# Ordering of the indirect scatter-add DMAs into the DRAM gate table: automatic serialisation replaced by a no-dependency group and explicit edges

A Trainium2 kernel in Tile, reviewed for correctness before it was run.

## The reference

~~~python
import math
import jax
import jax.numpy as jnp
from jax import lax
import numpy as np
D_MODEL = 1024
BATCH = 1
SEQ = 512
DEPTH = 1
N_HEADS_DIL = 6
N_HEADS_MOBA = 6
N_HEADS_MEM = 4
N_HEADS_MIX = N_HEADS_DIL + N_HEADS_MOBA + N_HEADS_MEM
HEAD_DIM = D_MODEL // N_HEADS_MIX
W_DIL = N_HEADS_DIL * HEAD_DIM
W_MOBA = N_HEADS_MOBA * HEAD_DIM
W_MEM = N_HEADS_MEM * HEAD_DIM
MIX_WIDTH = W_DIL + W_MOBA + W_MEM
IN_WIDTH = 3 * W_DIL + 3 * W_MOBA + W_MEM
DIL_CONFIGS = ((128, 1), (512, 4), (2048, 16))
BAND_BLOCK = 128
MOBA_BLOCK = 256
MOBA_TOPK = 3
MOBA_QBLOCK = 128
MEM_LEN = 256
PEER_HEADS = 8
PEER_NKEYS = 128
PEER_EXPERTS = PEER_NKEYS * PEER_NKEYS
PEER_TOPK = 16
PEER_DKEY = 256
PEER_CHUNK = 128
RMS_EPS = 1e-6
NEG_INF = -1e30
kernel_name = 'hymba_style_dilated_moba_mem_peer_layer'
def rms_norm(a, g):
    af = a.astype(jnp.float32)
    y = af * lax.rsqrt(jnp.mean(af * af, axis=-1, keepdims=True) + RMS_EPS)
    return (y * g.astype(jnp.float32)).astype(a.dtype)
def split_heads(a, n_heads):
    b, s, _ = a.shape
    return a.reshape(b, s, n_heads, HEAD_DIM).transpose(0, 2, 1, 3)
def merge_heads(a):
    b, h, s, dh = a.shape
    return a.transpose(0, 2, 1, 3).reshape(b, s, h * dh)
def alibi_slopes(n):
    return jnp.exp2(-8.0 * jnp.arange(1, n + 1, dtype=jnp.float32) / n)
def dilated_branch(q, k, v, slopes, window, dilation):
    B, H, S, Dh = q.shape
    L = S // dilation
    n_blk = -(-L // BAND_BLOCK)
    Lp = n_blk * BAND_BLOCK
    reach = window // dilation
    def split(a):
        a = a.reshape(B, H, L, dilation, Dh).transpose(0, 1, 3, 2, 4)
        a = jnp.pad(a, ((0, 0), (0, 0), (0, 0), (0, Lp - L), (0, 0)))
        return a.reshape(B, H, dilation, n_blk, BAND_BLOCK, Dh)
    def with_prev(a):
        prev = jnp.pad(a, ((0, 0), (0, 0), (0, 0), (1, 0), (0, 0), (0, 0)))[:, :, :, :-1]
        return jnp.concatenate([prev, a], axis=4)
    qb = split(q)
    kc = with_prev(split(k))
    vc = with_prev(split(v))
    s = jnp.einsum('bhrnqd,bhrnkd->bhrnqk', qb, kc).astype(jnp.float32) * (1.0 / math.sqrt(Dh))
    ql = jnp.arange(BAND_BLOCK)[:, None]
    kl = jnp.arange(2 * BAND_BLOCK)[None, :]
    delta = BAND_BLOCK + ql - kl
    blk = jnp.arange(n_blk)[:, None, None]
    valid = (delta >= 0) & (delta <= reach) & (blk * BAND_BLOCK - BAND_BLOCK + kl[None] >= 0)
    bias = -slopes[:, None, None, None, None] * (delta * dilation).astype(jnp.float32)
    s = jnp.where(valid, s + bias, NEG_INF)
    m = jnp.max(s, axis=-1, keepdims=True)
    p = jnp.exp(s - m)
    den = jnp.sum(p, axis=-1, keepdims=True)
    lse = m[..., 0] + jnp.log(den[..., 0])
    o = jnp.einsum('bhrnqk,bhrnkd->bhrnqd', p.astype(v.dtype), vc) / den.astype(v.dtype)
    def merge(a):
        tail = a.shape[5:]
        a = a.reshape((B, H, dilation, Lp) + tail)[:, :, :, :L]
        a = jnp.moveaxis(a, 2, 3)
        return a.reshape((B, H, S) + tail)
    return merge(o), merge(lse)
def dilated_mixture(q, k, v, slopes):
    outs, lses = [], []
    for window, dilation in DIL_CONFIGS:
        o, l = dilated_branch(q, k, v, slopes, window, dilation)
        outs.append(o)
        lses.append(l)
    wts = jax.nn.softmax(jnp.stack(lses, axis=0), axis=0).astype(q.dtype)
    return jnp.einsum('cbhs,cbhsd->bhsd', wts, jnp.stack(outs, axis=0))
def moba_attention(q, k, v, slopes):
    B, H, S, Dh = q.shape
    n_blk = -(-S // MOBA_BLOCK)
    Sp = n_blk * MOBA_BLOCK
    pad = ((0, 0), (0, 0), (0, Sp - S), (0, 0))
    kb = jnp.pad(k, pad).reshape(B, H, n_blk, MOBA_BLOCK, Dh)
    vb = jnp.pad(v, pad).reshape(B, H, n_blk, MOBA_BLOCK, Dh)
    k_mean = jnp.mean(kb.astype(jnp.float32), axis=3).astype(k.dtype)
    gate = jnp.einsum('bhsd,bhnd->bhsn', q, k_mean).astype(jnp.float32)
    n_past = jnp.arange(S) // MOBA_BLOCK
    past = jnp.arange(n_blk)[None, :] < n_past[:, None]
    gate = jnp.where(past, gate, NEG_INF)
    k_sel = min(MOBA_TOPK, n_blk)
    _, sel = lax.top_k(gate, k_sel)
    n_qb = S // MOBA_QBLOCK
    qq = q.reshape(B, H, n_qb, MOBA_QBLOCK, Dh).transpose(0, 2, 1, 3, 4).reshape(B * n_qb, H, MOBA_QBLOCK, Dh)
    ss = sel.reshape(B, H, n_qb, MOBA_QBLOCK, k_sel).transpose(0, 2, 1, 3, 4).reshape(B * n_qb, H, MOBA_QBLOCK, k_sel)
    b_ids = jnp.repeat(jnp.arange(B, dtype=jnp.int32), n_qb)
    n_ids = jnp.tile(jnp.arange(n_qb, dtype=jnp.int32), B)
    head = jnp.arange(H)[:, None, None]
    scale = 1.0 / math.sqrt(Dh)
    n_sel_keys = k_sel * MOBA_BLOCK
    def step(args):
        q_blk, sel_blk, b, n = args
        kb_b = lax.dynamic_index_in_dim(kb, b, axis=0, keepdims=False)
        vb_b = lax.dynamic_index_in_dim(vb, b, axis=0, keepdims=False)
        t_q = n * MOBA_QBLOCK + jnp.arange(MOBA_QBLOCK)
        k_g = kb_b[head, sel_blk]
        v_g = vb_b[head, sel_blk]
        s_sel = jnp.einsum('hqd,hqjkd->hqjk', q_blk, k_g).astype(jnp.float32) * scale
        s_pos = sel_blk[..., None] * MOBA_BLOCK + jnp.arange(MOBA_BLOCK)
        ok = jnp.arange(k_sel)[None, :] < (t_q // MOBA_BLOCK)[:, None]
        dist_sel = (t_q[None, :, None, None] - s_pos).astype(jnp.float32)
        s_sel = jnp.where(ok[None, :, :, None], s_sel - slopes[:, None, None, None] * dist_sel, NEG_INF)
        own = (n * MOBA_QBLOCK) // MOBA_BLOCK
        k_own = lax.dynamic_index_in_dim(kb_b, own, axis=1, keepdims=False)
        v_own = lax.dynamic_index_in_dim(vb_b, own, axis=1, keepdims=False)
        o_pos = own * MOBA_BLOCK + jnp.arange(MOBA_BLOCK)
        dist_own = t_q[:, None] - o_pos[None, :]
        s_own = jnp.einsum('hqd,hkd->hqk', q_blk, k_own).astype(jnp.float32) * scale
        s_own = jnp.where(dist_own >= 0, s_own - slopes[:, None, None] * dist_own.astype(jnp.float32), NEG_INF)
        s_all = jnp.concatenate([s_sel.reshape(H, MOBA_QBLOCK, n_sel_keys), s_own], axis=-1)
        p = jax.nn.softmax(s_all, axis=-1).astype(v.dtype)
        p_sel = p[..., :n_sel_keys].reshape(H, MOBA_QBLOCK, k_sel, MOBA_BLOCK)
        p_own = p[..., n_sel_keys:]
        return (jnp.einsum('hqjk,hqjkd->hqd', p_sel, v_g)
                + jnp.einsum('hqk,hkd->hqd', p_own, v_own))
    out = lax.map(step, (qq, ss, b_ids, n_ids))
    return out.reshape(B, n_qb, H, MOBA_QBLOCK, Dh).transpose(0, 2, 1, 3, 4).reshape(B, H, S, Dh)
def memory_attention(q, k, v):
    s = jnp.einsum('bhsd,bhmd->bhsm', q, k).astype(jnp.float32) * (1.0 / math.sqrt(q.shape[-1]))
    p = jax.nn.softmax(s, axis=-1).astype(v.dtype)
    return jnp.einsum('bhsm,bhmd->bhsd', p, v)
def peer_ffn(h, w_q, sub1, sub2, u, v):
    B, S, D = h.shape
    half = PEER_DKEY // 2
    qry = (h @ w_q).reshape(B, S, PEER_HEADS, PEER_DKEY)
    s1 = jnp.einsum('bshd,hkd->bshk', qry[..., :half], sub1).astype(jnp.float32)
    s2 = jnp.einsum('bshd,hkd->bshk', qry[..., half:], sub2).astype(jnp.float32)
    v1, i1 = lax.top_k(s1, PEER_TOPK)
    v2, i2 = lax.top_k(s2, PEER_TOPK)
    cand = (v1[..., :, None] + v2[..., None, :]).reshape(B, S, PEER_HEADS, PEER_TOPK * PEER_TOPK)
    cand_idx = (i1[..., :, None] * PEER_NKEYS + i2[..., None, :]).reshape(B, S, PEER_HEADS, PEER_TOPK * PEER_TOPK)
    top_s, pos = lax.top_k(cand, PEER_TOPK)
    expert = jnp.take_along_axis(cand_idx, pos, axis=-1)
    gate = jax.nn.softmax(top_s, axis=-1)
    T = B * S
    E = PEER_HEADS * PEER_TOPK
    n_chunk = T // PEER_CHUNK
    hx = h.reshape(n_chunk, PEER_CHUNK, D)
    ex = expert.reshape(n_chunk, PEER_CHUNK, E)
    gx = gate.reshape(n_chunk, PEER_CHUNK, E).astype(h.dtype)
    def step(args):
        x_c, e_c, g_c = args
        a = jnp.einsum('cd,ced->ce', x_c, u[e_c])
        w = jax.nn.gelu(a.astype(jnp.float32), approximate=False).astype(x_c.dtype) * g_c
        return jnp.einsum('ce,ced->cd', w, v[e_c])
    return lax.map(step, (hx, ex, gx)).reshape(B, S, D)
def hybrid_layer(x, mem, g_mix, w_in, qg_dil, kg_dil, qg_moba, kg_moba, qg_mem, kg_mem, g_memtok, w_mem_kv,
                 og_dil, og_moba, og_mem, w_out, g_ffn, w_peer_q, sub1, sub2, peer_u, peer_v):
    slopes = alibi_slopes(N_HEADS_DIL + N_HEADS_MOBA)
    sl_dil, sl_moba = slopes[0::2], slopes[1::2]
    hn = rms_norm(x, g_mix)
    proj = hn @ w_in
    cuts = [W_DIL, 2 * W_DIL, 3 * W_DIL, 3 * W_DIL + W_MOBA, 3 * W_DIL + 2 * W_MOBA, 3 * W_DIL + 3 * W_MOBA]
    q_d, k_d, v_d, q_b, k_b, v_b, q_m = jnp.split(proj, cuts, axis=-1)
    q_d = rms_norm(split_heads(q_d, N_HEADS_DIL), qg_dil)
    k_d = rms_norm(split_heads(k_d, N_HEADS_DIL), kg_dil)
    o_dil = dilated_mixture(q_d, k_d, split_heads(v_d, N_HEADS_DIL), sl_dil)
    q_b = rms_norm(split_heads(q_b, N_HEADS_MOBA), qg_moba)
    k_b = rms_norm(split_heads(k_b, N_HEADS_MOBA), kg_moba)
    o_moba = moba_attention(q_b, k_b, split_heads(v_b, N_HEADS_MOBA), sl_moba)
    kv = rms_norm(mem, g_memtok) @ w_mem_kv
    k_m, v_m = jnp.split(kv, 2, axis=-1)
    q_m = rms_norm(split_heads(q_m, N_HEADS_MEM), qg_mem)
    k_m = rms_norm(split_heads(k_m, N_HEADS_MEM), kg_mem)
    o_mem = memory_attention(q_m, k_m, split_heads(v_m, N_HEADS_MEM))
    y = jnp.concatenate([rms_norm(merge_heads(o_dil), og_dil),
                         rms_norm(merge_heads(o_moba), og_moba),
                         rms_norm(merge_heads(o_mem), og_mem)], axis=-1) @ w_out
    x = x + y
    x = x + peer_ffn(rms_norm(x, g_ffn), w_peer_q, sub1, sub2, peer_u, peer_v)
    return x
def setup_inputs(seed: int = 0) -> dict:
    key = jax.random.key(seed)
    ks = jax.random.split(key, 24)
    def nrm(k, shape, scale):
        return jax.random.normal(k, shape, jnp.float32) * scale
    def gain(k, n):
        return 1.0 + 0.02 * jax.random.normal(k, (DEPTH, n), jnp.float32)
    return {
        'x': nrm(ks[0], (BATCH, SEQ, D_MODEL), 1.0),
        'mem': nrm(ks[1], (BATCH, MEM_LEN, D_MODEL), 1.0),
        'g_mix': gain(ks[2], D_MODEL),
        'w_in': nrm(ks[3], (DEPTH, D_MODEL, IN_WIDTH), D_MODEL ** -0.5),
        'qg_dil': gain(ks[4], HEAD_DIM),
        'kg_dil': gain(ks[5], HEAD_DIM),
        'qg_moba': gain(ks[6], HEAD_DIM),
        'kg_moba': gain(ks[7], HEAD_DIM),
        'qg_mem': gain(ks[8], HEAD_DIM),
        'kg_mem': gain(ks[9], HEAD_DIM),
        'g_memtok': gain(ks[10], D_MODEL),
        'w_mem_kv': nrm(ks[11], (DEPTH, D_MODEL, 2 * W_MEM), D_MODEL ** -0.5),
        'og_dil': gain(ks[12], W_DIL),
        'og_moba': gain(ks[13], W_MOBA),
        'og_mem': gain(ks[14], W_MEM),
        'w_out': nrm(ks[15], (DEPTH, MIX_WIDTH, D_MODEL), MIX_WIDTH ** -0.5),
        'g_ffn': gain(ks[16], D_MODEL),
        'w_peer_q': nrm(ks[17], (DEPTH, D_MODEL, PEER_HEADS * PEER_DKEY), D_MODEL ** -0.5),
        'peer_subkeys_1': nrm(ks[18], (DEPTH, PEER_HEADS, PEER_NKEYS, PEER_DKEY // 2), (PEER_DKEY // 2) ** -0.5),
        'peer_subkeys_2': nrm(ks[19], (DEPTH, PEER_HEADS, PEER_NKEYS, PEER_DKEY // 2), (PEER_DKEY // 2) ** -0.5),
        'peer_u': nrm(ks[20], (DEPTH, PEER_EXPERTS, D_MODEL), D_MODEL ** -0.5),
        'peer_v': nrm(ks[21], (DEPTH, PEER_EXPERTS, D_MODEL), PEER_HEADS ** -0.5),
    }
def reference(x, mem, g_mix, w_in, qg_dil, kg_dil, qg_moba, kg_moba, qg_mem, kg_mem, g_memtok, w_mem_kv,
              og_dil, og_moba, og_mem, w_out, g_ffn, w_peer_q, peer_subkeys_1, peer_subkeys_2, peer_u, peer_v):
    h = x
    for layer in range(DEPTH):
        h = hybrid_layer(h, mem, g_mix[layer], w_in[layer], qg_dil[layer], kg_dil[layer], qg_moba[layer],
                         kg_moba[layer], qg_mem[layer], kg_mem[layer], g_memtok[layer], w_mem_kv[layer],
                         og_dil[layer], og_moba[layer], og_mem[layer], w_out[layer], g_ffn[layer],
                         w_peer_q[layer], peer_subkeys_1[layer], peer_subkeys_2[layer], peer_u[layer],
                         peer_v[layer])
    return h
_drawn_inputs = setup_inputs
def setup_inputs(seed=0):
    import zlib
    import numpy as np
    out = dict(_drawn_inputs(seed))
    spreads = {}
    factors = {'qg_dil': 4.972,
     'kg_dil': 4.667,
     'qg_moba': 3.966,
     'kg_moba': 4.3,
     'qg_mem': 4.263,
     'kg_mem': 3.915,
     'g_memtok': 3.308,
     'og_dil': 14.389,
     'og_moba': 14.006,
     'og_mem': 17.158,
     'g_ffn': 11.228}
    for name, (base, spread) in spreads.items():
        noise = np.random.default_rng([zlib.crc32(name.encode()), seed]).standard_normal(out[name].shape)
        drawn = base * np.exp(spread * noise) if base else spread * noise
        out[name] = jnp.asarray(drawn.astype(out[name].dtype))
    for name, factor in factors.items():
        out[name] = (out[name] * factor).astype(out[name].dtype)
    return out
~~~

## The kernel before

This version passed the check below.

~~~python
import math
from contextlib import ExitStack
import numpy as np
import concourse.bass as bass
import concourse.tile as tile
from concourse import mybir
from concourse.masks import make_identity
from concourse._compat import with_exitstack
F32 = mybir.dt.float32
F32R = mybir.dt.float32r
BF16 = mybir.dt.bfloat16
I32 = mybir.dt.int32
U32 = mybir.dt.uint32
AF = mybir.ActivationFunctionType
ALU = mybir.AluOpType
AX = mybir.AxisListType
PSUM = bass.MemoryType.PSUM
DRAM = bass.MemoryType.DRAM
P = 128
S = 512
NT = S // P
D = 1024
KD = D // P
HD = 64
NPAIR = 14
NM = 256
NK = 128
PH = 8
TK = 16
NSLOT = PH * TK
EPS = 1e-6
GC = 0
DC = [c for c in range(NT) if c != GC]
NSP = 104
LEAD = 2
NB = 4
BANKS = dict(s=4, t=2, o=2)
CYC = "stosstos"
WB = 4
SCB = 4
RH = 4
GR = 1.0
TD = P * len(DC)
GROUPS = ((0, 1, 2), (3, 4, 5), (6, 7))
NCAND = 50
CAND = [(a, TK // (a + 1)) for a in range(8)]
@with_exitstack
def layer_kernel(ctx, tc, x, xT, memT, mem, w_in, w_kv, w_out, w_q, cols, qk_gain, g_bc, subT, bias_tab,
                 uT, u, v, out):
    nc = tc.nc
    V, A, G, T, DMA = nc.vector, nc.scalar, nc.gpsimd, nc.tensor, nc.sync
    def tile_pool(**kw):
        return tc.tile_pool(reuse_waits="tile", **kw)
    top = ctx.enter_context(tc.tile_pool(name="top", bufs=1))
    dram = ctx.enter_context(tc.tile_pool(name="dram", bufs=1, space=DRAM))
    st = ctx.enter_context(tile_pool(name="st", bufs=8))
    xd = [dram.tile([P, D], F32, name=f"xd{c}") for c in range(NT)]
    gd = dram.tile([NK, P, TD], F32, name="gd")
    ad = [dram.tile([P, TD], F32, name=f"ad{b}") for b in range(NSP)]
    ident = top.tile([P, P], F32, name="ident")
    make_identity(nc, ident)
    half = top.tile([P, 32], F32, name="half")
    G.memset(half, -0.5)
    iota = top.tile([P, NK], F32, name="iota")
    G.iota(iota, pattern=[[1, NK]], base=0, channel_multiplier=0, allow_small_or_imprecise_dtypes=True)
    cs = top.tile([P, 4 * KD], F32, name="cs")
    DMA.dma_start(cs, cols)
    gq = top.tile([P, 6], F32, name="gq")
    DMA.dma_start(gq, qk_gain)
    gprod = top.tile([P, 3], F32, name="gprod")
    V.tensor_mul(gprod, gq[:, 0:3], gq[:, 3:6])
    def split(hi, lo, src, e_lo=None):
        A.activation(hi, src, AF.Copy)
        return (e_lo or V).tensor_sub(lo, src, hi.bitcast(F32))
    def split_gain(hi, lo, src, g):
        A.activation(hi, src, AF.Copy, scale=g)
        V.scalar_tensor_tensor(lo, src, g, hi.bitcast(F32), ALU.mult, ALU.subtract)
    def mm3(o, a, b, start, stop):
        (ah, al), (bh, bl) = a, b
        T.matmul(o, ah, bh, start=start, stop=False)
        T.matmul(o, ah, bl, start=False, stop=False)
        T.matmul(o, al, bh, start=False, stop=stop)
    def inv_root(dst, ssum, n, width):
        t = st.tile([P, width], F32, tag="ir", name="ir")
        V.tensor_scalar(t, ssum, 1.0 / n, EPS, ALU.mult, ALU.add)
        G.tensor_tensor(dst, t, half[:, :width], ALU.pow)
    def row_rstd(src, name):
        junk = st.tile([P, D], BF16, tag="junk", name="junk", bufs=2)
        ss = st.tile([P, 1], F32, tag="ss", name="ss")
        A.activation(junk, src, AF.Square, accum_out=ss)
        r = top.tile([P, 1], F32, name=name)
        inv_root(r, ss, D, 1)
        return r
    pps = ctx.enter_context(tile_pool(name="pps", bufs=1, space=PSUM))
    turn = [0]
    def bank(tag=None):
        if tag is None:
            tag = CYC[turn[0] % len(CYC)]
            turn[0] += 1
        return pps.tile([P, S], F32, tag=tag, name=tag, bufs=BANKS[tag])
    def quarters(t):
        return t.rearrange("p (a b) -> p a b", b=P)
    at_scope = ctx.enter_context(ExitStack())
    at = at_scope.enter_context(tile_pool(name="attn", bufs=1))
    qT = at.tile([P, 8, S], F32, name="qT")
    kT = at.tile([P, 12, S], F32, name="kT")
    kmT = at.tile([P, 4, NM], F32, name="kmT")
    vt = at.tile([P, NT, 12, P], F32, name="vt")
    vm = at.tile([P, 2, 4, P], F32, name="vm")
    tab0 = at.tile([P, 3, S], F32, name="tab0")
    for t in (kmT, vm, kT, vt):
        G.memset(t, 0.0)
    with tile_pool(name="proj", bufs=1) as pj:
        later = []
        def stream_rstd(src, n, name):
            r = []
            for c in range(n):
                t = pj.tile([P, D], F32, tag="xs", name="xs", bufs=2)
                DMA.dma_start(t, src[c * P:(c + 1) * P, :])
                r.append(row_rstd(t, f"{name}{c}"))
            return r
        def load_T(src, n, gcol, name):
            hi = pj.tile([P, KD, n], F32R, name=name + "h")
            lo = pj.tile([P, KD, n], F32R, name=name + "l")
            def step(k):
                raw = pj.tile([P, n], F32, tag=name + "r", name=name + "r", bufs=3)
                DMA.dma_start(raw, src[k * P:(k + 1) * P, :])
                split_gain(hi[:, k, :], lo[:, k, :], raw, cs[:, gcol * KD + k:gcol * KD + k + 1])
            return (hi, lo), step
        def gemm_block(wsrc, aT, nchunk, done, a_step=None):
            raws = []
            for j in range(2):
                raw = pj.tile([P, 4, 512], F32, tag="wraw", name="wraw", bufs=3)
                for i in range(4 if a_step else 1):
                    if a_step:
                        a_step(4 * j + i)
                    sl = slice(i, i + 1) if a_step else slice(0, 4)
                    DMA.dma_start(raw[:, sl, :], wsrc[:, 4 * j + sl.start:4 * j + sl.stop, :])
                raws.append(raw)
            if a_step:
                if nchunk == NT:
                    rx.extend(stream_rstd(x, NT, "rx"))
                else:
                    rm.extend(stream_rstd(mem, 2, "rm"))
            acc = [bank() for _ in range(nchunk)]
            for k in range(KD):
                if k == 4:
                    for f in later:
                        f()
                    later.clear()
                hi = pj.tile([P, 512], F32R, tag="whi", name="whi", bufs=4)
                lo = pj.tile([P, 512], F32R, tag="wlo", name="wlo", bufs=4)
                split(hi, lo, raws[k // 4][:, k % 4, :])
                for c in range(nchunk):
                    mm3(acc[c], [t[:, k, c * P:(c + 1) * P] for t in aT], (hi, lo), k == 0, k == KD - 1)
            for c in range(nchunk):
                done(c, acc[c])
        def heads_raw(src, rstd, nh, c):
            w = nh * HD
            raw = pj.tile([P, 512], F32, tag="hraw", name="hraw", bufs=4)
            if c % 2:
                A.activation(raw[:, :w], src, AF.Copy, scale=rstd)
            else:
                V.tensor_scalar(raw[:, :w], src, rstd, None, ALU.mult)
            return raw
        def heads_norm(raw, nh):
            w = nh * HD
            sq = pj.tile([P, 512], F32, tag="hsq", name="hsq", bufs=2)
            A.activation(sq[:, :w], raw[:, :w], AF.Square)
            ss = st.tile([P, 8], F32, tag="hss", name="hss")
            V.tensor_reduce(ss[:, :nh], sq[:, :w].rearrange("p (h d) -> p h d", d=HD), AX.X, ALU.add)
            f = st.tile([P, 8], F32, tag="hf", name="hf")
            inv_root(f[:, :nh], ss[:, :nh], HD, nh)
            rv = raw[:, :w].rearrange("p (h d) -> p h d", d=HD)
            V.tensor_mul(rv, rv, f[:, :nh, None].to_broadcast([P, nh, HD]))
        def transposed(raw, npair):
            ps = quarters(bank())
            for i in range(npair):
                T.transpose(ps[:, i, :], raw[:, i * P:(i + 1) * P], ident)
            return ps
        def put_k(ps, dst):
            V.tensor_copy(dst[0:64, 0::2, :], ps[0:64])
            A.activation(dst[64:128, 1::2, :], ps[64:128], AF.Copy)
        def put_v(src, dst, rstd):
            s_ = src.rearrange("p (j i d) -> p j i d", i=2, d=HD)
            V.tensor_scalar(dst[:, 0::2, 0:HD], s_[:, :, 0, :], rstd, None, ALU.mult)
            A.activation(dst[:, 1::2, HD:P], s_[:, :, 1, :], AF.Copy, scale=rstd)
        xT_s, x_step = load_T(xT, S, 0, "xt")
        memT_s, mem_step = load_T(memT, NM, 1, "mt")
        rm, rx = [], []
        def mem_done(c, acc):
            raw = heads_raw(acc[:, 0:256], rm[c], 4, c)
            put_v(acc[:, 256:512], vm[:, c], rm[c])
            heads_norm(raw, 4)
            later.append(lambda: put_k(transposed(raw, 2)[:, 0:2, :], kmT[:, :, c * P:(c + 1) * P]))
        def blk_done(b):
            def done(c, acc):
                if b == 4:
                    put_v(acc, vt[:, c, 4:12], rx[c])
                    return
                nh = 8 if b < 3 else 4
                raw = heads_raw(acc[:, :nh * HD], rx[c], nh, c)
                if b == 3:
                    put_v(acc[:, 256:512], vt[:, c, 0:4], rx[c])
                heads_norm(raw, nh)
                t = slice(c * P, (c + 1) * P)
                def finish():
                    ps = transposed(raw, nh // 2)
                    if b < 2:
                        V.tensor_scalar(qT[:, 3 * b:3 * b + 3, t], ps[:, 0:3, :], gprod[:, b:b + 1], None, ALU.mult)
                        put_k(ps[:, 3:4, :], kT[:, 6 * b:6 * b + 2, t])
                    elif b == 2:
                        put_k(ps[:, 0:2, :], kT[:, 2:6, t])
                        put_k(ps[:, 2:4, :], kT[:, 8:12, t])
                    else:
                        V.tensor_scalar(qT[:, 6:8, t], ps[:, 0:2, :], gprod[:, 2:3], None, ALU.mult)
                later.append(finish)
            return done
        for b in range(5):
            if b == 2:
                DMA.dma_start(tab0, bias_tab[0:3].rearrange("h p u -> p h u"))
            gemm_block(w_in[b], xT_s, NT, blk_done(b), None if b else x_step)
            if b == 0:
                gemm_block(w_kv[0], memT_s, 2, mem_done, mem_step)
        for f in later:
            f()
    peer = ctx.enter_context(tile_pool(name="peer", bufs=1, side="right"))
    hg = peer.tile([P, D], F32, name="hg")
    ga = [peer.tile([P, D], F32, name=f"ga{i}") for i in range(2)]
    av = peer.tile([P, NSLOT], F32, name="av")
    gate_g = peer.tile([P, NSLOT], F32, name="gate_g")
    gw = peer.tile([P, NSLOT], F32, name="gw")
    exp_g = peer.tile([P, NSLOT], I32, name="exp_g")
    tv = [[peer.tile([P, PH, TK], F32, name=f"tv{c}{i}") for i in range(2)] for c in range(NT)]
    ti = [[peer.tile([P, PH, TK], U32, name=f"ti{c}{i}") for i in range(2)] for c in range(NT)]
    def attention(chunks, yT, rg, name):
        base, W = chunks[0] * P, len(chunks) * P
        n_evac = 0
        last = chunks[-1]
        with tile_pool(name=f"sm{name}", bufs=2) as sm:
            TW = (last + 1) * P
            nkm = max(TW, NM)
            tab = sm.tile([P, 9, TW], F32, name="tab", bufs=1)
            for i in range(3):
                DMA.dma_start(tab[:, 3 * i:3 * i + 3, :],
                              bias_tab[3 * i + 3:3 * i + 6, :, S - TW:S].rearrange("h p u -> p h u"))
            ones = sm.tile([P, P], F32, name="ones", bufs=1)
            V.memset(ones, 1.0)
            zero = ga[1]
            V.memset(zero, 0.0)
            cells = gd.rearrange("b p t -> (b p t)").rearrange("(p r w) -> p r w", p=P, w=D)
            for r in range(0, NK * TD // D, 8):
                DMA.dma_start(cells[:, r:r + 8, :], zero[:, None, :].to_broadcast([P, 8, D]))
            sqs = []
            for pair in range(8):
                o_ps = bank("o")
                pTs = []
                for i in range(2):
                    h = 2 * pair + i
                    pT = sm.tile([P, max(last + 1, 2), W], F32, tag="pT", name="pT")
                    pTs.append(pT)
                    for c in chunks:
                        tq = slice(c * P, (c + 1) * P)
                        to = slice(c * P - base, (c + 1) * P - base)
                        nk = (c + 1) * P if h < 12 else NM
                        s_ps = bank("s")
                        T.matmul(s_ps[:, :nk], qT[:, pair, tq], kT[:, h, 0:nk] if h < 12 else kmT[:, h - 12, :],
                                 start=True, stop=True)
                        p = sm.tile([P, nkm], F32, tag="p", name="p", bufs=3)
                        m, nm, den = (st.tile([P, 1], F32, tag=n_, name=n_) for n_ in ("m", "nm", "den"))
                        if h < 12:
                            sb = sm.tile([P, TW], F32, tag="sb", name="sb", bufs=3)
                            V.tensor_tensor_reduce(sb[:, :nk], s_ps[:, :nk], (tab0[:, h, TW - nk:TW] if h < 3 else tab[:, h - 3, TW - nk:TW]), 0.125, -3e38,
                                                   ALU.add, ALU.max, m)
                            V.tensor_scalar(nm, m, -1.0, None, ALU.mult)
                            A.activation(p[:, :nk], sb[:, :nk], AF.Exp, bias=nm, accum_out=den)
                        else:
                            V.tensor_reduce(m, s_ps[:, :nk], AX.X, ALU.max)
                            V.tensor_scalar(nm, m, -0.125, None, ALU.mult)
                            A.activation(p[:, :nk], s_ps[:, :nk], AF.Exp, bias=nm, scale=0.125, accum_out=den)
                        V.reciprocal(den, den)
                        V.tensor_scalar(p[:, :nk], p[:, :nk], den, None, ALU.mult)
                        t_ps = quarters(bank("t"))
                        nb = nk // P
                        for kb in range(nb):
                            T.transpose(t_ps[:, kb, :], p[:, kb * P:(kb + 1) * P], ident)
                        if n_evac % 3 != 2:
                            A.activation(pT[:, 0:nb, to], t_ps[:, 0:nb, :], AF.Copy)
                        else:
                            V.tensor_copy(pT[:, 0:nb, to], t_ps[:, 0:nb, :])
                        n_evac += 1
                mms = []
                for i in range(2):
                    h = 2 * pair + i
                    for kb in range(last + 1 if h < 12 else 2):
                        q0 = max(kb * P - base, 0) if h < 12 else 0
                        mms.append((vt[:, kb, h, :] if h < 12 else vm[:, kb, h - 12, :], pTs[i][:, kb, q0:W], q0))
                for n_, (l, r, q0) in enumerate(mms):
                    T.matmul(o_ps[:, q0:W], l, r, start=n_ == 0, stop=n_ == len(mms) - 1)
                split_gain(yT[0][:, pair, :], yT[1][:, pair, :], o_ps, cs[:, 2 * KD + pair:2 * KD + pair + 1])
                sq = sm.tile([P, W], F32, tag="sq", name="sq", bufs=4)
                A.activation(sq, o_ps, AF.Square)
                sqs.append(sq)
                for gi, grp in enumerate(GROUPS):
                    if pair != grp[-1]:
                        continue
                    gs = quarters(bank("o"))
                    for c in range(len(chunks)):
                        for n_, sq in enumerate(sqs):
                            T.matmul(gs[:, c, :], sq[:, c * P:(c + 1) * P], ones, start=n_ == 0,
                                     stop=n_ == len(sqs) - 1)
                    inv_root(rg[:, gi, :], gs[:, :, 0], P * len(sqs), len(chunks))
                    sqs = []
    w_pieces = {}
    def w_piece(n, k2):
        raw = flat().rearrange("p (m k d) -> p m k d", m=4, d=P)
        DMA.dma_start(raw, w_q[4 * n:4 * n + 4, :, 2 * k2:2 * k2 + 2, :].rearrange("m p k d -> p m k d"))
        hi, lo = (qp.tile([P, 4, 2, P], F32R, tag=t_, name=t_, bufs=WB) for t_ in ("hi", "lo"))
        split(hi, lo, raw, V if n == 0 and k2 % 2 == 0 else G)
        w_pieces[n, k2] = (hi, lo)
    def mix_out(chunks, yT, rg, hT, name):
        n_c = len(chunks)
        with tile_pool(name=f"wo{name}", bufs=2) as wo:
            xs = [gr.tile([P, D], F32, tag="row", name="xc") for c in chunks]
            gb = None
            for gi in (0, 2, 1):
                ks = GROUPS[gi]
                acc = [[bank(CYC[2 * c + n]) for n in range(2)] for c in range(n_c)]
                parts = []
                for k in ks:
                    raw = flat()
                    DMA.dma_start(raw, w_out[k * P:(k + 1) * P, :])
                    hi = wo.tile([P, D], F32R, tag="hi", name="hi", bufs=3)
                    lo = wo.tile([P, D], F32R, tag="lo", name="lo", bufs=3)
                    split(hi, lo, raw, G if k % 2 else V)
                    parts.append((hi, lo))
                if gb is None:
                    for c, t in zip(chunks, xs):
                        DMA.dma_start(t, x[c * P:(c + 1) * P, :])
                    gb = ga[0]
                    DMA.dma_start(gb, g_bc.to_broadcast([P, D]))
                for k, c in [(k, c) for c in range(n_c) for k in ks]:
                    for n in range(2):
                        mm3(acc[c][n], [t[:, k, chunks[c] * P:(chunks[c] + 1) * P] for t in yT],
                            [t[:, n * 512:(n + 1) * 512] for t in parts[k - ks[0]]], k == ks[0], k == ks[-1])
                for c in range(n_c):
                    for n in range(2):
                        sl = xs[c][:, n * 512:(n + 1) * 512]
                        V.scalar_tensor_tensor(sl, acc[c][n], rg[:, gi, chunks[c]:chunks[c] + 1], sl, ALU.mult, ALU.add)
            for i, c in enumerate(chunks):
                if i == 1:
                    for k2 in range(KD // 2):
                        w_piece(0, k2)
                DMA.dma_start(xd[c], xs[i])
                r = row_rstd(xs[i], f"rh{c}")
                h = hg if c == GC else ga[1]
                V.scalar_tensor_tensor(h, xs[i], r, gb, ALU.mult, ALU.mult)
                for k4 in range(2):
                    t_ps = bank()
                    for k in range(4):
                        kk = k4 * 4 + k
                        T.transpose(t_ps[:, k * P:(k + 1) * P], h[:, kk * P:(kk + 1) * P], ident)
                    hi, lo = (t[:, 4 * k4:4 * k4 + 4, c * P:(c + 1) * P] for t in hT)
                    split(hi, lo, quarters(t_ps))
    def top16(n, src, vals, idx, pool, tag):
        rest = [pool.tile([P, n], F32, tag=f"{tag}{q % 4}", name=f"{tag}{q % 4}", bufs=1) for q in range(len(src))]
        for q, s_ in enumerate(src):
            V.max(vals[q][:, 0:8], s_)
        for q, s_ in enumerate(src):
            V.max_index(idx[q][:, 0:8], vals[q][:, 0:8], s_)
        for q, s_ in enumerate(src):
            V.match_replace(rest[q], vals[q][:, 0:8], s_, -3e38)
        for q in range(len(src)):
            V.max(vals[q][:, 8:16], rest[q])
        for q in range(len(src)):
            V.max_index(idx[q][:, 8:16], vals[q][:, 8:16], rest[q])
    def route(c, q0=0, nq=PH):
        qs = slice(q0, q0 + nq)
        def tile_(shape, name, dtype=F32, bufs=1):
            return rp.tile([P] + shape, dtype, tag=f"{name}{nq}", name=name, bufs=bufs)
        tf = [tile_([nq, TK], f"tf{i}") for i in range(2)]
        big = 0 if c == GC else 1
        V.tensor_scalar(tf[big], ti[c][big][:, qs, :], float(NK), None, ALU.mult)
        V.tensor_copy(tf[1 - big], ti[c][1 - big][:, qs, :])
        cv = tile_([nq, NCAND], "cv")
        ci = tile_([nq, NCAND], "ci")
        for d_, (one, two) in ((cv, [t[:, qs, :] for t in tv[c]]), (ci, tf)):
            off = 0
            for a, n in CAND:
                V.tensor_add(d_[:, :, off:off + n], two[:, :, 0:n], one[:, :, a:a + 1].to_broadcast([P, nq, n]))
                off += n
            V.tensor_add(d_[:, :, off:off + 8], one[:, :, 8:16], two[:, :, 0:1].to_broadcast([P, nq, 8]))
        wv = tile_([nq, TK], "wv")
        wi = tile_([nq, TK], "wi", U32)
        for q in range(0, nq, 4):
            some = range(q, min(q + 4, nq))
            top16(NCAND, [cv[:, r, :] for r in some], [wv[:, r, :] for r in some], [wi[:, r, :] for r in some], rp, "w")
        wf = tile_([nq, TK], "wf")
        V.tensor_copy(wf, wi)
        ex = tile_([nq, TK], "ex")
        for q in range(nq):
            eq = rp.tile([P, TK, NCAND], F32, tag="eq", name="eq", bufs=2)
            V.tensor_tensor(eq, wf[:, q, :, None].to_broadcast([P, TK, NCAND]),
                            iota[:, None, 0:NCAND].to_broadcast([P, TK, NCAND]), ALU.is_equal)
            (G if c == GC else V).tensor_mul(eq, eq, ci[:, q, None, :].to_broadcast([P, TK, NCAND]))
            V.tensor_reduce(ex[:, q, :], eq, AX.X, ALU.add)
        wm = tile_([nq], "wm")
        V.tensor_copy(wm, wv[:, :, 0])
        pe = tile_([nq, TK], "pe")
        V.tensor_sub(pe, wv, wm[:, :, None].to_broadcast([P, nq, TK]))
        A.activation(pe, pe, AF.Exp)
        sg = tile_([nq], "sg")
        V.tensor_reduce(sg, pe, AX.X, ALU.add)
        V.reciprocal(sg, sg)
        rb = sg[:, :, None].to_broadcast([P, nq, TK])
        ef = ex.rearrange("p h k -> p (h k)")
        sl = slice(q0 * TK, (q0 + nq) * TK)
        if c == GC:
            V.tensor_mul(gate_g[:, sl].rearrange("p (h k) -> p h k", k=TK), pe, rb)
            V.tensor_copy(exp_g[:, sl], ef)
            return
        V.tensor_mul(gates[c][:, sl].rearrange("p (h k) -> p h k", k=TK), pe, rb)
        V.tensor_scalar(places[c][:, sl], ef, float(TD), column[:, DC.index(c):DC.index(c) + 1], ALU.mult, ALU.add)
        scatter(c, q0, nq)
    put = {}
    def scatter(c, q0, nq):
        cells = gd.rearrange("b p t -> (b p t)")[:, None]
        for h in range(q0, q0 + nq):
            for s_ in range(h * TK, (h + 1) * TK):
                ins = G.indirect_dma_start(
                    out=cells, out_offset=bass.IndirectOffsetOnAxis(ap=places[c][:, s_:s_ + 1], axis=0),
                    in_=gates[c][:, s_:s_ + 1], in_offset=None, compute_op=ALU.add)
                put.setdefault((c, h), []).append(ins)
    def gather(table, s_):
        row = gr.tile([P, D], F32, tag="row", name="row")
        G.indirect_dma_start(out=row, out_offset=None, in_=table,
                             in_offset=bass.IndirectOffsetOnAxis(ap=exp_g[:, s_:s_ + 1], axis=0))
        return row
    def gather_all():
        for s_ in range(NSLOT):
            row = gather(u, s_)
            V.scalar_tensor_tensor(row, row, 1.0, hg, ALU.mult, ALU.mult, accum_out=av[:, s_:s_ + 1])
            yield
        ge = peer.tile([P, NSLOT], F32, name="ge")
        A.activation(ge, av, AF.Gelu)
        V.tensor_mul(gw, ge, gate_g)
        for s_ in range(NSLOT):
            row = gather(v, s_)
            if s_ % 2:
                A.activation(row, row, AF.Copy, scale=gw[:, s_:s_ + 1])
                G.tensor_add(ga[1], ga[1], row)
            else:
                V.scalar_tensor_tensor(ga[0], row, gw[:, s_:s_ + 1], ga[0], ALU.mult, ALU.add)
            yield
    lp = ctx.enter_context(tile_pool(name="lp", bufs=1, side="right"))
    yT = [lp.tile([P, KD, S], F32R, name=f"yT{i}") for i in range(2)]
    rg = lp.tile([P, 3, NT], F32, name="rg")
    fp = ctx.enter_context(tile_pool(name="fp", bufs=3, side="right"))
    def flat():
        return fp.tile([P, D], F32, tag="flat", name="flat")
    attention(list(range(NT)), yT, rg, "l")
    at_scope.close()
    hp = ctx.enter_context(tile_pool(name="hp", bufs=1, side="right"))
    hT = [hp.tile([P, KD, S], F32R, name=f"hT{i}") for i in range(2)]
    gr = ctx.enter_context(tile_pool(name="gr", bufs=4, side="right"))
    ub = ctx.enter_context(tile_pool(name="ub", bufs=2))
    halves, last_lo = {}, []
    def u_parts(b, i, e_lo):
        ur = flat().rearrange("p (k e) -> p k e", e=NK)
        DMA.dma_start(ur, uT[b])
        halves[b] = [t.rearrange("p k t -> p (k t)")[:, i * D:(i + 1) * D].rearrange("p (k e) -> p k e", e=NK)
                     for t in yT]
        last_lo.append(split(*halves[b], ur, e_lo))
    def a_block(b):
        us = halves.pop(b)
        ap = bank("t")[:, :TD]
        for k in range(KD):
            mm3(ap, [t[:, k, :] for t in us], [t[:, k, S - TD:] for t in hT], k == 0, k == KD - 1)
        ag = ub.tile([P, TD], F32, tag="ag", name="ag", bufs=3)
        A.activation(ag, ap, AF.Gelu)
        return ag
    with tile_pool(name="qa", bufs=1) as qa, tile_pool(name="qp", bufs=2) as qp:
        mix_out([GC] + DC, yT, rg, hT, "l")
        for t in ga:
            G.memset(t, 0.0)
        rp = ctx.enter_context(tile_pool(name="rp", bufs=1, side="right"))
        gates = {c: rp.tile([P, NSLOT], F32, name=f"gates{c}") for c in DC}
        places = {c: rp.tile([P, NSLOT], I32, name=f"places{c}") for c in DC}
        column = rp.tile([P, len(DC)], F32, name="column")
        G.iota(column, pattern=[[P, len(DC)]], base=0, channel_multiplier=1, allow_small_or_imprecise_dtypes=True)
        sub = qa.tile([P, 2 * PH, NK], F32, name="sub", bufs=1)
        for n in range(4):
            for k2 in range(KD // 2):
                if (n, k2) not in w_pieces:
                    w_piece(n, k2)
            if n == 0:
                DMA.dma_start(sub, subT)
            w = [w_pieces[n, k2] for k2 in range(KD // 2)]
            acc = quarters(bank("s"))
            for k in range(KD):
                mm3(acc, [t[:, k, GC * P:(GC + 1) * P] for t in hT], [t[:, :, k % 2, :] for t in w[k // 2]],
                    k == 0, k == KD - 1)
            qy = qa.tile([P, 4, P], F32, tag="qyg", name="qyg", bufs=1)
            A.activation(qy, acc, AF.Copy)
            tr = quarters(bank("o"))
            for i in range(4):
                T.transpose(tr[:, i, :], qy[:, i, :], ident)
            qt = qa.tile([P, 4, P], F32, tag="qt", name="qt", bufs=1)
            A.activation(qt, tr, AF.Copy)
            sc = quarters(bank("o"))
            for i in range(4):
                T.matmul(sc[:, i, :], qt[:, i, :], sub[:, 4 * n + i, :], start=True, stop=True)
            sx = qa.tile([P, 4, P], F32, tag="sx", name="sx", bufs=SCB)
            A.activation(sx, sc, AF.Copy)
            top16(NK, [sx[:, i, :] for i in range(4)], [tv[GC][i % 2][:, 2 * n + i // 2, :] for i in range(4)],
                  [ti[GC][i % 2][:, 2 * n + i // 2, :] for i in range(4)], qp, "r")
            route(GC, q0=2 * n, nq=2)
            for i in range(4):
                m = 4 * n + i
                acc = bank("s")[:, :TD]
                for k in range(KD):
                    mm3(acc, [t[:, i, k % 2, :] for t in w[k // 2]], [t[:, k, S - TD:] for t in hT],
                        k == 0, k == KD - 1)
                qy = qp.tile([P, TD], F32, tag="qy", name="qy")
                A.activation(qy, acc, AF.Copy)
                sc = quarters(bank("o"))[:, 0:len(DC), :]
                for j in range(len(DC)):
                    T.matmul(sc[:, j, :], qy[:, j * P:(j + 1) * P], sub[:, m, :], start=True, stop=True)
                sx = qa.tile([P, 4, P], F32, tag="sx", name="sx", bufs=SCB)[:, 0:len(DC), :]
                A.activation(sx, sc, AF.Copy)
                top16(NK, [sx[:, j, :] for j in range(len(DC))], [tv[c][m % 2][:, m // 2, :] for c in DC],
                      [ti[c][m % 2][:, m // 2, :] for c in DC], qp, "r")
            if (n + 1) % (RH // 2) == 0:
                for c in DC:
                    route(c, 2 * (n + 1) - RH, RH)
    loaded = 0
    steps = gather_all()
    for b in range(NSP):
        while loaded < min(b + 4, NSP):
            u_parts(loaded, loaded % 4, V)
            loaded += 1
        DMA.dma_start(ad[b], a_block(b))
        for s_ in range(int(GR * b), int(GR * (b + 1))):
            with tc.issue_after(last_lo[-1].ins):
                next(steps)
    vs_src = v.rearrange("(a b) w -> b a w", b=NK)
    with tile_pool(name="vb", bufs=2) as vb:
        acc = [[bank("ssssoo"[2 * c + n]) for n in range(2)] for c in range(len(DC))]
        inl, spl = (list(range(r0, r1, NB)) for r0, r1 in ((NSP, NK), (0, NSP)))
        starts, a, b = [], 0, 0
        while a + b < len(inl) + len(spl):
            if a < len(inl) and (b == len(spl) or a < LEAD or (a - LEAD) * len(spl) <= b * (len(inl) - LEAD)):
                starts.append(inl[a])
                a += 1
            else:
                starts.append(spl[b])
                b += 1
        order = [b + i for b in starts for i in range(NB)]
        later = {b: a for b, a in zip([b for b in order if b >= NSP], [b for b in order if b >= NSP][1:])}
        gtiles = {}
        def w_block(n, b, ag):
            if ag is None:
                ag = vb.tile([P, TD], F32, tag="agr", name="agr", bufs=3)
                DMA.dma_start(ag, ad[b])
            g0 = b // NB * NB
            if g0 not in gtiles:
                gt = vb.tile([P, NB, TD], F32, tag="gt", name="gt")
                DMA.dma_start(gt, gd[g0:g0 + NB].rearrange("b p t -> p b t"))
                gtiles[g0] = gt
            gt = gtiles[g0]
            vr = vb.tile([P, D], F32, tag="vr", name="vr", bufs=3)
            DMA.dma_start(vr, vs_src[b])
            vs = [t.rearrange("p k t -> p (k t)")[:, (2 + n % 2) * D:(3 + n % 2) * D] for t in yT]
            split(vs[0], vs[1], vr)
            w = vb.tile([P, TD], F32, tag="w", name="w")
            V.tensor_mul(w, ag, gt[:, b % NB, :])
            ws = [vb.tile([P, TD], F32R, tag=f"ws{i}", name=f"ws{i}") for i in range(2)]
            split(ws[0], ws[1], w)
            for ci_ in range(len(DC)):
                for k in range(2):
                    mm3(acc[ci_][k], [t[:, ci_ * P:(ci_ + 1) * P] for t in ws],
                        [t[:, k * 512:(k + 1) * 512] for t in vs], n == 0, n == NK - 1)
        pend = None
        for n, b in enumerate(order):
            if b >= NSP:
                for a in (b, later.get(b)):
                    if a is not None and a not in halves and a >= loaded:
                        u_parts(a, a % 2, G)
                        loaded = a + 1
                ag = a_block(b)
            else:
                ag = None
            if pend is not None:
                w_block(*pend)
            pend = (n, b, ag)
        w_block(*pend)
        for _ in steps:
            pass
        for c in [GC] + DC:
            xr = vb.tile([P, D], F32, tag="xr", name="xr", bufs=3)
            DMA.dma_start(xr, xd[c])
            if c == GC:
                for t in ga:
                    V.tensor_add(xr, xr, t)
            else:
                for k in range(2):
                    sl = xr[:, k * 512:(k + 1) * 512]
                    V.tensor_add(sl, sl, acc[DC.index(c)][k])
            DMA.dma_start(out[c * P:(c + 1) * P, :], xr)
def _bias_table():
    slopes = np.exp2(-8.0 * np.arange(1, 13, dtype=np.float64) / 12)
    order = list(range(0, 12, 2)) + list(range(1, 12, 2))
    dist = np.arange(P)[:, None] + 384 - np.arange(S)[None, :]
    n = (dist <= 128) * 1 + (dist % 4 == 0) * 1 + (dist % 16 == 0) * 1
    out = np.empty((12, P, S), np.float64)
    for h, s in enumerate(order):
        base = -slopes[s] * dist
        if h < 6:
            t = np.where(n > 0, base + np.log(np.maximum(n, 1)), -1e30)
        else:
            t = base
        out[h] = np.where(dist >= 0, t * 8.0, -1e30)
    return out.astype(np.float32)
def _layout(i):
    f = lambda a: np.ascontiguousarray(np.asarray(a))
    w = f(i['w_in'])[0]
    c = [0, 384, 768, 1152, 1536, 1920, 2304, 2560]
    qd, kd, vd, qb, kb, vb, qm = (w[:, c[j]:c[j + 1]] for j in range(7))
    w = np.concatenate([qd, kd[:, :P], qb, kb[:, :P], kd[:, P:], kb[:, P:], qm, vd, vb], axis=1)
    blk = lambda a, n: f(a.reshape(KD, P, n, 512).transpose(2, 1, 0, 3))
    col = lambda a: np.asarray(a)[0].reshape(KD, P).T
    og = np.concatenate([np.asarray(i[n]) for n in ('og_dil', 'og_moba', 'og_mem')], axis=1)
    two = lambda a: np.tile(np.asarray(a)[0], 2)[:, None]
    sub = np.stack([np.asarray(i['peer_subkeys_1'])[0], np.asarray(i['peer_subkeys_2'])[0]], axis=1)
    u = np.asarray(i['peer_u'])[0]
    return {
        'x': f(i['x'])[0], 'xT': f(np.asarray(i['x'])[0].T), 'memT': f(np.asarray(i['mem'])[0].T),
        'mem': f(i['mem'])[0],
        'w_in': blk(w, 5), 'w_kv': blk(np.asarray(i['w_mem_kv'])[0], 1), 'w_out': f(i['w_out'])[0],
        'w_q': f(np.asarray(i['w_peer_q'])[0].reshape(KD, P, 2 * PH, P).transpose(2, 1, 0, 3)),
        'cols': f(np.concatenate([col(i['g_mix']), col(i['g_memtok']), col(og), col(i['g_ffn'])], axis=1)),
        'qk_gain': f(np.concatenate([two(i[n]) for n in ('qg_dil', 'qg_moba', 'qg_mem', 'kg_dil', 'kg_moba',
                                                         'kg_mem')], axis=1)),
        'g_bc': f(i['g_ffn']),
        'subT': f(sub.reshape(2 * PH, NK, P).transpose(2, 0, 1)),
        'bias_tab': _bias_table(),
        'uT': f(u.reshape(NK, NK, KD, P).transpose(1, 3, 2, 0)),
        'u': f(u), 'v': f(i['peer_v'])[0],
    }
def kernel(**inputs):
    import concourse.bacc as _bacc
    from concourse.bass_utils import run_bass_kernel_spmd as _run
    nc = _bacc.Bacc("TRN2", target_bir_lowering=False, num_devices=1)
    arrays = _layout(inputs)
    args = [nc.dram_tensor(n, a.shape, mybir.dt.from_np(a.dtype), kind="ExternalInput").ap()
            for n, a in arrays.items()]
    args.append(nc.dram_tensor("out", (S, D), F32, kind="ExternalOutput").ap())
    with tile.TileContext(nc, schedule_with_timeline_sim=True) as tc:
        layer_kernel(tc, *args)
    r = _run(nc, [arrays], core_ids=[0])
    return r.results[0]["out"].reshape(1, S, D)
~~~

## The change

The scatter of routed gates into `gd` issues 384 small accumulating DMAs, and Tile orders each behind the one before it because all of them name the whole table. The change lets them overlap wherever their cells cannot coincide: a token's 16 experts within one head differ, and different chunks own different token columns. Only the same chunk's previous head, or the zero fill for head 0, is kept as a predecessor. The loads of `gd` are tied explicitly to every chunk's last head, and scatters are issued head by head across the chunks so that each head's wait has other chunks' work in front of it.

~~~diff
--- before.py
+++ after.py
@@ -232,8 +232,9 @@
     gw = peer.tile([P, NSLOT], F32, name="gw")
     exp_g = peer.tile([P, NSLOT], I32, name="exp_g")
     tv = [[peer.tile([P, PH, TK], F32, name=f"tv{c}{i}") for i in range(2)] for c in range(NT)]
     ti = [[peer.tile([P, PH, TK], U32, name=f"ti{c}{i}") for i in range(2)] for c in range(NT)]
+    blank = []
     def attention(chunks, yT, rg, name):
         base, W = chunks[0] * P, len(chunks) * P
         n_evac = 0
         last = chunks[-1]
@@ -249,9 +250,9 @@
             zero = ga[1]
             V.memset(zero, 0.0)
             cells = gd.rearrange("b p t -> (b p t)").rearrange("(p r w) -> p r w", p=P, w=D)
             for r in range(0, NK * TD // D, 8):
-                DMA.dma_start(cells[:, r:r + 8, :], zero[:, None, :].to_broadcast([P, 8, D]))
+                blank.append(DMA.dma_start(cells[:, r:r + 8, :], zero[:, None, :].to_broadcast([P, 8, D])).ins)
             sqs = []
             for pair in range(8):
                 o_ps = bank("o")
                 pTs = []
@@ -420,18 +421,26 @@
             V.tensor_copy(exp_g[:, sl], ef)
             return
         V.tensor_mul(gates[c][:, sl].rearrange("p (h k) -> p h k", k=TK), pe, rb)
         V.tensor_scalar(places[c][:, sl], ef, float(TD), column[:, DC.index(c):DC.index(c) + 1], ALU.mult, ALU.add)
-        scatter(c, q0, nq)
     put = {}
-    def scatter(c, q0, nq):
+    def after(ins, earlier):
+        for e in earlier:
+            tc.add_manual_dep(ins, e.name, mybir.DependencyInfo(mybir.DependencyClass.Sync, mybir.DependencyReason.DATA))
+    def scatter(c, h):
         cells = gd.rearrange("b p t -> (b p t)")[:, None]
-        for h in range(q0, q0 + nq):
-            for s_ in range(h * TK, (h + 1) * TK):
-                ins = G.indirect_dma_start(
-                    out=cells, out_offset=bass.IndirectOffsetOnAxis(ap=places[c][:, s_:s_ + 1], axis=0),
-                    in_=gates[c][:, s_:s_ + 1], in_offset=None, compute_op=ALU.add)
-                put.setdefault((c, h), []).append(ins)
+        some = []
+        for s_ in range(h * TK, (h + 1) * TK):
+            ins = G.indirect_dma_start(
+                out=cells, out_offset=bass.IndirectOffsetOnAxis(ap=places[c][:, s_:s_ + 1], axis=0),
+                in_=gates[c][:, s_:s_ + 1], in_offset=None, compute_op=ALU.add).ins
+            if put or some:
+                tc.declare_no_dep(ins, group="put", reason="a head's experts differ, and so do chunks' tokens",
+                                  keep=put[c, h - 1] if h else [])
+            after(ins, put[c, h - 1] if h else blank)
+            some.append(ins)
+            tc.add_to_no_dep_group("put", ins)
+        put[c, h] = some
     def gather(table, s_):
         row = gr.tile([P, D], F32, tag="row", name="row")
         G.indirect_dma_start(out=row, out_offset=None, in_=table,
                              in_offset=bass.IndirectOffsetOnAxis(ap=exp_g[:, s_:s_ + 1], axis=0))
@@ -530,10 +539,14 @@
                 A.activation(sx, sc, AF.Copy)
                 top16(NK, [sx[:, j, :] for j in range(len(DC))], [tv[c][m % 2][:, m // 2, :] for c in DC],
                       [ti[c][m % 2][:, m // 2, :] for c in DC], qp, "r")
             if (n + 1) % (RH // 2) == 0:
+                heads = range(2 * (n + 1) - RH, 2 * (n + 1))
                 for c in DC:
-                    route(c, 2 * (n + 1) - RH, RH)
+                    route(c, heads[0], RH)
+                for h in heads:
+                    for c in DC:
+                        scatter(c, h)
     loaded = 0
     steps = gather_all()
     for b in range(NSP):
         while loaded < min(b + 4, NSP):
@@ -564,9 +577,10 @@
                 DMA.dma_start(ag, ad[b])
             g0 = b // NB * NB
             if g0 not in gtiles:
                 gt = vb.tile([P, NB, TD], F32, tag="gt", name="gt")
-                DMA.dma_start(gt, gd[g0:g0 + NB].rearrange("b p t -> p b t"))
+                after(DMA.dma_start(gt, gd[g0:g0 + NB].rearrange("b p t -> p b t")).ins,
+                      [e for c in DC for e in put[c, PH - 1]])
                 gtiles[g0] = gt
             gt = gtiles[g0]
             vr = vb.tile([P, D], F32, tag="vr", name="vr", bufs=3)
             DMA.dma_start(vr, vs_src[b])
~~~

## The check

The check is the build for the chip, then a run in the instruction-level simulator with its race detector on. The run must end, and the outputs must be finite and agree with the reference within bounds. The ways it can end:

A. it passes
B. a data race: two accesses to the same memory (SBUF, PSUM or DRAM) that nothing orders, a PSUM bank conflict among them
C. a semaphore race: a wait that different increments can meet, or an increment or clear that is not ordered with a wait and can change what the wait sees
D. deadlock or hang: instructions wait on each other for ever, whether the build finds the cycle, the simulator stops, or the run times out
E. NaN or inf turns up in an output or on the way
F. wrong values: finite, but they differ from the reference by more than the check allows
G. a read of memory that was never written or still holds another tile's data, or an access out of bounds
H. the build refuses the kernel: no space, an operand or instruction that the hardware rules do not allow, or a check of the builder such as low-precision accumulation
I. the chip stops the program with an error

## The review, before the run

**Cell addresses.** A cell is `ef * TD + column`, with `column = p + 128 * DC.index(c)`. The largest is about 16383·384 + 383 ≈ 6.29M, below 2^24, so the fp32 arithmetic is exact and in bounds.
- One DMA carries 128 partitions with 128 different columns, so no index repeats inside a DMA.
- Chunks 1, 2 and 3 use columns 0–127, 128–255 and 256–383, so two chunks never share a cell.
- Within a head, the 16 slots are distinct candidates and therefore distinct experts.
- Two heads of one token can pick the same expert. That is the only real overlap, and the accumulate would lose an addend there. The Trainium skill's DMA page says an accumulate's read and later write are not held together, so a semaphore wait is needed.

**Head to head.** `after(ins, put[c, h - 1] if h else blank)` gives each of the 16 scatters of (c, h) a Sync edge to all 16 of (c, h-1). By induction, head 7 follows heads 0–6 of its chunk. Keys exist when used: n=1 gives heads 0–3 and n=3 gives heads 4–7. The loop is h outside and c inside, so `put[c, 3]` is filled before head 4.

**Zero fill.** `gd` holds 128·128·384 words, which is 48 rows of 1024 per partition. `range(0, 48, 8)` gives 6 DMAs, all collected in `blank`. Dropping the edge to the previous scatter could lose the inherited order behind the fill, but every head-0 scatter names `blank` directly. Later heads inherit it.

**Readers.** Each `gt` load names all 48 instructions of `put[c, PH-1]` for c in DC, which covers all 384 scatters and the fill. Nothing writes `gd` afterwards.

**Scatter operands.** `gates[c]` and `places[c]` are written by `route` on VectorE. Those producers are not in group "put", so their automatic edges remain. The second `route` writes columns 64–127 while first-half scatters may still read columns 0–63; these are disjoint. Both tiles come from bufs=1 slots of `rp`, have per-chunk names, and live to the end.

**First use of the group.** `if put or some` skips the declaration for the very first scatter, when the group has no member. That scatter keeps its natural edge to the fill.

**Deadlock.** Every new edge points to earlier program order. The Pool queue never waits on Pool work behind it. Moving `scatter` out of `route` leaves `rp` temporaries untouched.

**Semaphores.** More software DMAs are now mutually unordered than the eight SW lanes. Tile already has to handle lane reuse for hardware loads. The same bookkeeping should apply here.

**Ties.** Two equal candidates could give one expert twice if `max_index` returned the same position. With sums near 50 (ulp 3.8e-6), the expected number of ties inside a top 16 over 3072 rows is roughly 0.2. Even then a duplicate needs that behaviour of `max_index`, which is not established.

**Builder calls.** `add_manual_dep` is called without `reason=`. The edge direction (later instruction first, earlier one by name) matches how `issue_after` draws its edge. A duplicate edge on the first scatter should be harmless.

**Least trust.** `tc.declare_no_dep(ins, group="put", ...)` leaves scatters unordered whose access pattern is nominally all of `cells`. If the race detector takes that pattern as the footprint, rather than the indexed cells, it reports a race although no bytes coincide. True disjointness speaks against a race if the detector takes the indexed cells.

Chances: A 63%, B 18%, C 4%, D 2%, E 1%, F 3%, G 1%, H 7%, I 1%.

Forecast: A

## The result

The version passed the check. It also gave the right result on a Trainium2 chip.

## An earlier try

An earlier version of this change failed with a data race:

~~~text
RaceCondition: Single-core race (core 0)
READ(gd_67) without proper synchronization with prior op WRITE(gd_67) that updates DMASW7_49 to 160, but this READ only waited on DMASW7_49 >= 144. Both are SDMA packets (numbered per (queue, engine) ring, over the whole run, in the order their producers registered them): prior is packet #79 on SWDGE queue 0 (qPoolDynamic) engine 15; current is packet #86 on SWDGE queue 0 (qPoolDynamic) engine 15: same ring (engine 15), but no packet from #79 up to (not including) #86 carries DMB, and a bit on the later packet itself orders nothing before it. Remedy: DMB on the earlier packet (or one between t [cut]
Prior Instruction I-4207 :  PL DMACopy wait:S[DMASW7_49]>=144 out=[dt.float32@gd_67_set:[[1, 6291456], [1, 1]]] in=[dt.float32@gates2_3133_set+11:[[128, 128], [1, 1]], dt.int32@places2_3136_set+11:[[128, 128], [1, 1]], R[Pool_last_index_4205]] queue=qPoolDynamic mode=Copy oob_is_err=True cce_op=AluOpType.add single_packet=False ant_dge_precooked=False  update:S[DMASW7_49]+=16
[cut]
~~~

From that version to this one:

~~~diff
--- before.py
+++ after.py
@@ -422,24 +422,24 @@
             return
         V.tensor_mul(gates[c][:, sl].rearrange("p (h k) -> p h k", k=TK), pe, rb)
         V.tensor_scalar(places[c][:, sl], ef, float(TD), column[:, DC.index(c):DC.index(c) + 1], ALU.mult, ALU.add)
-        scatter(c, q0, nq)
     put = {}
     def after(ins, earlier):
         for e in earlier:
             tc.add_manual_dep(ins, e.name, mybir.DependencyInfo(mybir.DependencyClass.Sync, mybir.DependencyReason.DATA))
-    def scatter(c, q0, nq):
+    def scatter(c, h):
         cells = gd.rearrange("b p t -> (b p t)")[:, None]
-        for h in range(q0, q0 + nq):
-            put[c, h] = []
-            for s_ in range(h * TK, (h + 1) * TK):
-                ins = G.indirect_dma_start(
-                    out=cells, out_offset=bass.IndirectOffsetOnAxis(ap=places[c][:, s_:s_ + 1], axis=0),
-                    in_=gates[c][:, s_:s_ + 1], in_offset=None, compute_op=ALU.add).ins
-                if put:
-                    tc.declare_no_dep(ins, group="put", reason="a head's experts differ, and so do chunks' tokens")
-                after(ins, put[c, h - 1] if h else blank)
-                put[c, h].append(ins)
-                tc.add_to_no_dep_group("put", ins)
+        some = []
+        for s_ in range(h * TK, (h + 1) * TK):
+            ins = G.indirect_dma_start(
+                out=cells, out_offset=bass.IndirectOffsetOnAxis(ap=places[c][:, s_:s_ + 1], axis=0),
+                in_=gates[c][:, s_:s_ + 1], in_offset=None, compute_op=ALU.add).ins
+            if put or some:
+                tc.declare_no_dep(ins, group="put", reason="a head's experts differ, and so do chunks' tokens",
+                                  keep=put[c, h - 1] if h else [])
+            after(ins, put[c, h - 1] if h else blank)
+            some.append(ins)
+            tc.add_to_no_dep_group("put", ins)
+        put[c, h] = some
     def gather(table, s_):
         row = gr.tile([P, D], F32, tag="row", name="row")
         G.indirect_dma_start(out=row, out_offset=None, in_=table,
@@ -540,8 +540,12 @@
                 top16(NK, [sx[:, j, :] for j in range(len(DC))], [tv[c][m % 2][:, m // 2, :] for c in DC],
                       [ti[c][m % 2][:, m // 2, :] for c in DC], qp, "r")
             if (n + 1) % (RH // 2) == 0:
+                heads = range(2 * (n + 1) - RH, 2 * (n + 1))
                 for c in DC:
-                    route(c, 2 * (n + 1) - RH, RH)
+                    route(c, heads[0], RH)
+                for h in heads:
+                    for c in DC:
+                        scatter(c, h)
     loaded = 0
     steps = gather_all()
     for b in range(NSP):
~~~

## Which parts matter

Each of these was run through the same check:

- the change without its part at lines 253 to 253 (from `DMA.dma_start(cells[:, r:r + 8, :], zero[:, None, :].to_broadcast([P, `) of the kernel before: passed the check
- the change without its part at lines 568 to 568 (from `DMA.dma_start(gt, gd[g0:g0 + NB].rearrange("b p t -> p b t"))`) of the kernel before: passed the check

## Why

**What must be ordered.** The review's arithmetic stands. Chunks own separate column ranges of 128, and the 16 slots of one head name different experts. The only scatters that can share a cell are different heads of the same chunk, where one token may pick one expert twice.

**Head after head.** Two lines carry this order. `keep=put[c, h - 1] if h else []` appears, by its name and the result, to exempt the previous head from the no-dependency declaration. `after(ins, put[c, h - 1] if h else blank)` names the same 16 instructions in a Sync edge. Head h then follows all 16 scatters of head h-1, and earlier heads by induction.

The earlier try points to what could break it. It had the same `after` line but declared the group without `keep`, and it failed with a race. The prior instruction, I-4207, is the scatter of `gates2` at `+11`: chunk 2, slot 11, head 0. The current one reads `gd` on `qPoolDynamic`. The `gt` loads and the zero fill go through `nc.sync`, so it is another scatter, reading its accumulate destination.

It is 7 ring packets later. If each scatter is one packet on that engine and they ran in code order, it is slot 18, in head 1. Its text is cut, so this is inference. On that reading, a manual edge from `after` was not enough while the declaration covered the same pair. That the declaration cancelled the edge is the likeliest reading; the builder's code is not shown.

**A second cure in the same step.** The passing version also changed the issue order. I-4207 waits for 144 on the lane it raises to 160, so it waits for the lane's previous DMA. If eight lanes are taken in turn, scatters eight or more apart are ordered anyway, and a distance of 7 is still open.

With `for h in heads:` outside and `for c in DC:` inside, the last scatter of (c, h-1) and the first of (c, h) are 33 apart in code order. That alone might have hidden the race. Ready work may be reordered, so it is no guarantee. `keep` without the new order, and the new order without `keep`, were not run.

**Scatters left unordered.** The message shows a nominal destination of all 6291456 words. Neighbours within one head have no edge, yet the passing version raised no race. In the earlier try a pair inside the declared group was still reported. The detector therefore appears neither to treat the nominal footprint as a conflict nor to be silenced by the declaration. That it compares the cells actually indexed fits both results.

**Zero fill and readers.** Removing the `blank.append(...)` part passed, and so did removing the `after(...)` around the `gt` load. Neither part is needed for this check when the other stays. The fill and the loads are never added to group "put", so the automatic edges between them and the scatters appear to remain. Removing both parts together was not run.

**Source operands.** `gates[c]` and `places[c]` are written by VectorE instructions outside the group, and no race on them was reported.

**Unsettled.** The race check judges one run's routing. How `declare_no_dep`, `keep` and `add_manual_dep` combine inside the builder is inferred from two results.

## On a chip

This version gave the right result on a Trainium2 chip, so the remaining doubt is timing and routing in other runs. The Trainium skill's page "DMA: Bandwidth & Descriptors" says an accumulating DMA reads its destination and writes it later with nothing holding the bytes, so a lost head-to-head order could drop an addend without any error.

## The review in hindsight

The forecast was right. What the review did well was isolating the one real overlap: "Two heads of one token can pick the same expert", with separate columns for chunks and distinct experts within a head.

The review has one real gap. It says `after(...)` "gives each of the 16 scatters of (c, h) a Sync edge" and treats that as proof. The earlier try had the same line and raced. The review never discusses `keep=put[c, h - 1] if h else []`, although the declaration two lines above `after` names the group that holds those predecessors. The conflict between "no dependency" and "wait for these" was visible in the code.

It also leaned on `blank` and on the explicit edges of the `gt` loads. The runs without each of these passed, so neither is needed in this check while the other stays. Its main worry, that the detector might take the whole table as the footprint, was a fair one; the pass speaks against it.

## What to carry to other kernels

When instructions are declared independent as a group, list the pairs inside the group that really can touch the same bytes, and check that the declaration itself exempts them. Here a manual edge added next to the declaration did not prevent a race in the earlier try, while the version that passed also had a `keep` list and a new issue order. For accumulating DMAs, same queue or same ring is no order: a later one that may hit the same cell must be ordered after the earlier one's completion.
